# A change to a kernel

A Trainium2 kernel in Tile for eight cores. Each change is traced through the code before it is run; then its result is given, and at the end why.

## The inputs

From the reference program:

~~~python
D_MODEL = 1024
BATCH = 1
SEQ = 1024
DEPTH = 1
HEAD_DIM = 64
SWA_Q_HEADS = 8
SWA_KV_HEADS = 2
SWA_GROUP = SWA_Q_HEADS // SWA_KV_HEADS
WINDOW = 128
SWA_BLOCK = 128
DIFF_HEADS = 4
DIFF_QBLOCK = 128
ROPE_THETA = 10000.0
N_EXPERTS = 32
TOP_K = 4
D_FF = D_MODEL
SWIGLU_LIMIT = 7.0
SWIGLU_ALPHA = 1.702
MOE_BLOCK = 128
RMS_EPS = 1e-5
SWA_Q_W = SWA_Q_HEADS * HEAD_DIM
SWA_KV_W = SWA_KV_HEADS * HEAD_DIM
DIFF_QK_W = DIFF_HEADS * 2 * HEAD_DIM
DIFF_V_W = DIFF_HEADS * 2 * HEAD_DIM
IN_SPLITS = (SWA_Q_W, SWA_KV_W, SWA_KV_W, DIFF_QK_W, DIFF_QK_W, DIFF_V_W, D_MODEL, D_MODEL)
IN_WIDTH = sum(IN_SPLITS)
kernel_name = "hybrid_swa_sink_diffattn_gated_moe"
_drawn_inputs = setup_float32
def setup_float32(seed: int = 0) -> dict:
    key = jax.random.key(0)
    ks = jax.random.split(key, 22)
    n = lambda k, shape, s: jax.random.normal(k, shape, jnp.float32) * s
    L, D, E, F = DEPTH, D_MODEL, N_EXPERTS, D_FF
    return {
        "x": n(ks[0], (BATCH, SEQ, D), 1.0),
        "attn_norm_g": 1.0 + n(ks[1], (L, D), 0.01),
        "w_in": n(ks[2], (L, D, IN_WIDTH), D ** -0.5),
        "b_in": n(ks[3], (L, IN_WIDTH), 0.02),
        "swa_sinks": n(ks[4], (L, SWA_Q_HEADS), 0.5),
        "diff_lambda_q1": n(ks[5], (L, HEAD_DIM), 0.1),
        "diff_lambda_k1": n(ks[6], (L, HEAD_DIM), 0.1),
        "diff_lambda_q2": n(ks[7], (L, HEAD_DIM), 0.1),
        "diff_lambda_k2": n(ks[8], (L, HEAD_DIM), 0.1),
        "diff_subln_g": 1.0 + n(ks[9], (L, 2 * HEAD_DIM), 0.01),
        "w_swa_out": n(ks[10], (L, SWA_Q_W, D), SWA_Q_W ** -0.5),
        "w_diff_out": n(ks[11], (L, DIFF_V_W, D), DIFF_V_W ** -0.5),
        "w_o": n(ks[12], (L, D, D), D ** -0.5),
        "ffn_norm_g": 1.0 + n(ks[13], (L, D), 0.01),
        "router_w": n(ks[14], (L, D, E), D ** -0.5),
        "router_b": n(ks[15], (L, E), 0.01),
        "w1": n(ks[16], (L, E, D, 2 * F), D ** -0.5),
        "b1": n(ks[17], (L, E, 2 * F), 0.01),
        "w2": n(ks[18], (L, E, F, D), F ** -0.5),
        "b2": n(ks[19], (L, E, D), 0.01),
        "final_norm_g": 1.0 + n(ks[20], (D,), 0.01),
    }
def setup_float32(seed=0):
    import zlib
    import numpy as np
    out = dict(_drawn_inputs(seed))
    spreads = {}
    factors = {'swa_sinks': 7.391,
     'diff_lambda_q1': 29.08,
     'diff_subln_g': 7.894,
     'b1': 8.0,
     'b2': 46.537,
     'final_norm_g': 200.0,
     'ffn_norm_g': 2.922,
     'router_b': 8.872}
    for name, (base, spread) in spreads.items():
        noise = np.random.default_rng([zlib.crc32(name.encode()), seed]).standard_normal(out[name].shape)
        drawn = base * np.exp(spread * noise) if base else spread * noise
        out[name] = __import__('jax').numpy.asarray(drawn.astype(out[name].dtype))
    for name, factor in factors.items():
        out[name] = (out[name] * factor).astype(out[name].dtype)
    return out
def setup_inputs():
    return {k: jnp.asarray(v).astype(jnp.bfloat16) for k, v in setup_float32(0).items()}
~~~

## The kernel

This version passes the check below. Parts that the changes do not touch are left out, as marked.

~~~python
import math
import ml_dtypes
import numpy as np
import concourse.bass as bass
from concourse import mybir
F32 = mybir.dt.float32
BF16 = mybir.dt.bfloat16
FP16 = mybir.dt.float16
U32 = mybir.dt.uint32
I32 = mybir.dt.int32
ACT = mybir.ActivationFunctionType
ALU = mybir.AluOpType
AX = mybir.AxisListType
SEQ = 1024
D = 1024
# ... lines 16 to 30 stand in the diff
    inv = 10000.0 ** (-np.arange(0, 64, 2, dtype=np.float32) / 64)
    ang = pos[:, None] * inv[None, :].astype(np.float32)
    c, s = np.cos(ang).T, np.sin(ang).T
    c64 = np.concatenate([c, c], 0)
    s64 = np.concatenate([-s, s], 0)
    tab = np.stack([np.concatenate([c64, c64], 0), np.concatenate([s64, s64], 0)], 1)
    return tab.astype(np.float16)
def _consts():
    i = np.arange(128)
    ident = np.eye(128)
# ... lines 41 to 44 left out
    tri = (i[:, None] < i[None, :]).astype(np.float64)
    ones = np.ones((128, 128))
    iota = np.broadcast_to(np.arange(128)[None, :], (128, 128))
    return np.concatenate([ident, perm, tri, ones, iota], 1).astype(np.float16)
# ... lines 49 to 53 left out
def _f_consts():
    p = np.arange(128)[:, None]
    thr = np.broadcast_to(np.array([128.0 * j for j in range(NT)] + [1e9])[None, :], (128, NT + 1))
    tokid = np.arange(NT)[None, :] * 128 + p
    return np.concatenate([thr, tokid, p, SEQ + p, -(SEQ + p)], 1).astype(np.float32)
def kernel(tc, ins, outs):
    nc = tc.nc
    out = outs[0]
    pid = nc.partition_id()
# ... lines 63 to 69 left out
    hdram = nc.dram_tensor("h_all", [SEQ, D], FP16)
    ydram = nc.dram_tensor("y_part", [SEQ + 128, D], BF16)
    from contextlib import ExitStack
    with ExitStack() as stk:
        cp = stk.enter_context(tc.sbuf_pool(name="consts", bufs=1))
# ... lines 75 to 84 left out
        def psC(shape):
            return psp[0].tile(shape, F32, name="psC", tag="C", bufs=nbuf["C"])
        def dep(i, on):
            if on is not None:
                tc.add_manual_dep(i.ins, on.ins.name, mybir.DependencyInfo(mybir.DependencyClass.Sync, mybir.DependencyReason.DATA), reason="prefetch order")
# ... lines 90 to 99 left out
        ident = cst[:, 0:128]
        perm = cst[:, 128:256]
        tri = cst[:, 256:384]
        ones = cst[:, 384:512]
        iota = cst[:, 512:640]
# ... lines 105 to 118 left out
        gall = cp.tile([128, NT, 32], F32, name="gall")
# ... lines 120 to 146 left out
        for h in range(2):
            hs = slice(h * 512, (h + 1) * 512)
            xn = wk.tile([128, 512], FP16, name="xn", tag="xn")
            nc.vector.scalar_tensor_tensor(xn[:], xl[:, hs], r1[:, 0:1], gat[:, hs], op0=ALU.mult, op1=ALU.mult)
            for k in range(4):
                nc.tensor.transpose(tp[:, h * 512 + k * 128 : h * 512 + (k + 1) * 128], xn[:, k * 128 : (k + 1) * 128], ident)
            nc.scalar.copy(hm[:].rearrange("p k c -> p (k c)")[:, hs], tp[:, hs])
        with tc.collective(replica_groups=GROUPS, shared_outs=[hA[:]], sems=2) as cc:
            incs = []
            for h in range(2):
                ks = slice(4 * h, 4 * h + 4)
# ... lines 158 to 160 left out
        mark = ap.tile([128, 1], FP16, name="mark")
        after_ag = nc.vector.tensor_copy(mark[:], hA[:, 7, 7, 127:128])
        bqf = ap.tile([128, 2], F32, name="bqf")
        dep(nc.vector.tensor_scalar(bqf[:, 0:1], bqk[:, 0:1], 0.125, None, op0=ALU.mult), after_ag)
        dep(nc.vector.tensor_copy(bqf[:, 1:2], bqk[:, 1:2]), after_ag)
        tab = ap.tile([128, 2, SEQ], FP16, name="tab")
        dep(nc.sync.dma_start(out=tab[:], in_=tab_d[:, :, :]), after_ag)
        dep(nc.sync.dma_start(out=wvg[:, :, 0:128], in_=wcols(1792 + (pid // 2) * 128, 128)), after_ag)
        dep(nc.sync.dma_start(out=wvg[:, :, 128:192], in_=wcols(640 + (pid // 4) * 64, 64)), after_ag)
        dep(nc.sync.dma_start(out=wvg[:, :, 192:320], in_=wcols(2304 + pid * 128, 128)), after_ag)
        dep(nc.sync.dma_start(out=wvg[:, :, 320:448], in_=wcols(3328 + pid * 128, 128)), after_ag)
# ... lines 172 to 177 left out
        dep(nc.gpsimd.dma_start(out=sink[:], in_=ins["swa_sinks"][0, bass.ds(pid, 1)].partition_broadcast(128)), after_ag)
        lamv = mp.tile([128, 4, 64], BF16, name="lamv")
        for i, k in enumerate(("diff_lambda_q1", "diff_lambda_q2", "diff_lambda_k1", "diff_lambda_k2")):
            dep(nc.gpsimd.dma_start(out=lamv[:, i, :], in_=ins[k][0].partition_broadcast(128)), after_ag)
        fc = cp.tile([128, 2 * NT + 4], F32, name="fc")
        dep(nc.gpsimd.dma_start(out=fc[:], in_=tok_d[:, :]), after_ag)
        thr = fc[:, 0 : NT + 1]
        tokid = fc[:, NT + 1 : 2 * NT + 1]
        prow = fc[:, 2 * NT + 1 : 2 * NT + 2]
        dum = fc[:, 2 * NT + 2 : 2 * NT + 3]
        ndum = fc[:, 2 * NT + 3 : 2 * NT + 4]
        sinkf = ap.tile([128, 1], F32, name="sinkf")
        nc.vector.tensor_copy(sinkf[:], sink[:])
        half = pid % 2
        w1t, w2t = {}, {}
        pend = []
        after = [after_ag]
        def big(**kw):
            i = nc.sync.dma_start(**kw)
# ... lines 197 to 213 stand in the diff
        wo = mp.tile([128, 8, D], BF16, name="wo")
        wsd = mp.tile([128, 8, D], BF16, name="wsd")
        big(out=wsd[:, 0:4, :], in_=ins["w_swa_out"][0].rearrange("(k p) c -> p k c", p=128))
        big(out=wsd[:, 4:8, :], in_=ins["w_diff_out"][0].rearrange("(k p) c -> p k c", p=128))
        for i in range(2):
            big(out=wo[:, i * 4 : (i + 1) * 4, :], in_=ins["w_o"][0, i * 512 : (i + 1) * 512, :].rearrange("(k p) c -> p k c", p=128))
        gsub = mp.tile([128, 128], BF16, name="gsub")
        dep(nc.gpsimd.dma_start(out=gsub[:], in_=ins["diff_subln_g"][0].partition_broadcast(128)), after_ag)
        gfin = cp.tile([128, D], BF16, name="gfin")
# ... lines 223 to 229 left out
        dep(nc.gpsimd.dma_start(out=ydram[:, :].rearrange("(t p) f -> p t f", p=128), in_=zt[:].to_broadcast([128, 9, D])), after_ag)
# ... lines 231 to 235 left out
        for k2 in range(2):
            for i, w in enumerate((wq, wkk)):
# ... lines 238 to 240 left out
        for i in range(2):
            pa = pas[i]
            q0 = ap.tile([128, SEQ], FP16, name=f"q0_{i}", tag="q0")
            qr = ap.tile([128, SEQ], FP16, name=f"qr_{i}")
            pr = psA()
            for h in range(2):
                hs = slice(h * 512, (h + 1) * 512)
                nc.scalar.activation(q0[:, hs], pa[:, hs], ACT.Identity, bias=bqf[:, i : i + 1], scale=(0.125 if i == 0 else 1.0))
                nc.tensor.matmul(pr[:, hs], lhsT=perm, rhs=q0[:, hs], start=True, stop=True)
                ta = wk.tile([128, 512], FP16, name="ta", tag="ta")
                nc.vector.tensor_tensor(ta[:], q0[:, hs], tab[:, 0, hs], op=ALU.mult)
                tb = wk.tile([128, 512], FP16, name="tb", tag="tb")
                nc.vector.tensor_tensor(tb[:], pr[:, hs], tab[:, 1, hs], op=ALU.mult)
                nc.vector.tensor_tensor(qr[:, hs], ta[:], tb[:], op=ALU.add)
            qk.append(qr)
        qT, kT = qk
        qx = ap.tile([65, SEQ], FP16, name="qx")
        kx = ap.tile([65, SEQ], FP16, name="kx")
# ... lines 259 to 261 left out
        V = ap.tile([128, NT, 194], FP16, name="V")
# ... lines 263 to 276 left out
        def maxima(n):
            kn = (n + 1) * 128
            S = psA()
# ... lines 280 to 312 left out
        for n in range(NT):
            nc.tensor.matmul(pm[0:65, n * 128 : (n + 1) * 128], lhsT=nmz[:, n, :], rhs=ident, start=True, stop=True)
# ... lines 315 to 317 left out
        for n in range(NT):
            nc.tensor.matmul(pm[0:1, n * 128 : (n + 1) * 128], lhsT=nmb[:, 8 + n : 9 + n], rhs=ident, start=True, stop=True)
        nc.vector.tensor_copy(nmr[:, 0:512], pm[0:1, 0:512])
        nc.scalar.copy(nmr[:, 512:1024], pm[0:1, 512:1024])
        es = ap.tile([128, 8], F32, name="es")
        nc.scalar.activation(es[:], nmb[:, 8:16], ACT.Exp, bias=sinkf[:, 0:1])
        snd = ap.tile([128, NT, 192], FP16, name="snd")
        rcv = mp.tile([128, NT, 192], FP16, name="rcv")
        one1 = ones[0:1, :]
        PT, PT2 = [], []
        for j in range(NT):
            q0_, w_ = j * 128, (NT - j) * 128
            S = psA()
            for c0 in range(0, w_, 512):
                c1 = min(w_, c0 + 512)
                nc.tensor.matmul(S[:, c0:c1], lhsT=kx[:, q0_ : q0_ + 128], rhs=qx[:, q0_ + c0 : q0_ + c1], start=True, stop=(c0 > 0))
                if c0 == 0:
                    nc.tensor.matmul(S[:, 0:128], lhsT=ident, rhs=mTcp[:, 0:128], start=False, stop=True)
            P = ap.tile([128, w_], FP16, name=f"PT{j}")
# ... lines 337 to 342 left out
            nc.tensor.matmul(S2[:, 0:w2_], lhsT=ident, rhs=mTcp[:, 0:w2_], start=False, stop=True)
            P = ap.tile([128, w2_], FP16, name=f"PS{j}")
# ... lines 345 to 348 left out
            if u == 0:
                po = psC([128, 2, 194])
# ... lines 351 to 354 left out
            if u == 1:
                nn = slice(n - 1, n + 1)
                den = wk.tile([128, 2, 2], F32, name="den", tag="den")
                nc.vector.tensor_copy(den[:, :, 0], po[:, :, 128])
                nc.vector.tensor_tensor(den[:, :, 1], po[:, :, 193], es[:, nn], op=ALU.add)
                nc.vector.reciprocal(den[:], den[:])
                nc.vector.tensor_tensor(snd[:, nn, 0:128], po[:, :, 0:128], den[:, :, 0:1].to_broadcast([128, 2, 128]), op=ALU.mult)
                nc.vector.tensor_tensor(snd[:, nn, 128:192], po[:, :, 129:193], den[:, :, 1:2].to_broadcast([128, 2, 64]), op=ALU.mult)
        with tc.collective(replica_groups=GROUPS, shared_outs=[rcv[:]], sems=1) as cc:
            (rs_,) = cc.sems
# ... lines 365 to 371 stand in the diff
        mark2 = mq.tile([128, 1], FP16, name="mark2")
# ... lines 373 to 379 stand in the diff
        dep(nc.gpsimd.dma_start(out=b2s[:], in_=ins["b2"][0]), after_a2a)
        wp2a = stk.enter_context(tc.sbuf_pool(name="wexp3", bufs=1, reuse_waits="tile"))
        after[0] = after_a2a
        pend.clear()
        load_expert(wp, 2, 2)
        load_expert(wp2a, 3, 3)
        lp = mq.tile([128, 2, 64], F32, name="lp")
        nc.vector.tensor_tensor(lp[:], lamv[:, 0:2, :], lamv[:, 2:4, :], op=ALU.mult)
        ls = mq.tile([128, 2], F32, name="ls")
        nc.vector.tensor_reduce(ls[:], lp[:], axis=AX.X, op=ALU.add)
        le = mq.tile([128, 2], F32, name="le")
        nc.scalar.activation(le[:], ls[:], ACT.Exp)
        nlam = mq.tile([128, 1], F32, name="nlam")
        nc.vector.tensor_tensor(nlam[:], le[:, 1:2], le[:, 0:1], op=ALU.subtract)
# ... lines 394 to 410 stand in the diff
        osw = mq.tile([128, 512], FP16, name="osw")
        nc.vector.tensor_copy(osw[:].rearrange("p (r f) -> p r f", r=8), rcv[:, :, 128:192])
        obq = mq.tile([128, 128], F32, name="obq", tag="obq", bufs=2)
        oss = mq.tile([128, 4], F32, name="oss")
        for h in range(4):
            nc.scalar.activation(obq[:], ob[:, h, :], ACT.Square, accum_out=oss[:, h : h + 1])
        orr = rstd_of(mq, oss[:], 128, 4, "on")
        obn = mq.tile([128, 4, 128], FP16, name="obn")
        for h in range(4):
            nc.vector.scalar_tensor_tensor(obn[:, h, :], ob[:, h, :], orr[:, h : h + 1], gs8[:], op0=ALU.mult, op1=ALU.mult)
        tp = psB()
        for j in range(4):
            nc.tensor.transpose(tp[:, j * 128 : (j + 1) * 128], osw[:, j * 128 : (j + 1) * 128], ident)
        oT = mq.tile([128, 1024], FP16, name="oT")
        nc.scalar.copy(oT[:, 0:512], tp[:, 0:512])
        tp = psB()
        for j in range(4):
            nc.tensor.transpose(tp[:, j * 128 : (j + 1) * 128], obn[:, j, :], ident)
        nc.scalar.copy(oT[:, 512:1024], tp[:, 0:512])
        mT = mq.tile([128, 1024], FP16, name="mT")
        for h in range(2):
            hs = slice(h * 512, (h + 1) * 512)
            rr_ = slice(4 * h, 4 * h + 4)
# ... lines 434 to 437 left out
            m1 = mq.tile([128, 4, 128], F32, name="m1", tag="m1", bufs=2)
            nc.vector.tensor_tensor(m1[:], pya[:, 0:512].rearrange("p (r f) -> p r f", r=4), sgr[:, rr_, 0:128], op=ALU.mult)
            m2 = mq.tile([128, 4, 128], F32, name="m2", tag="m2", bufs=2)
            nc.vector.tensor_tensor(m2[:], pya[:, 512:1024].rearrange("p (r f) -> p r f", r=4), sgr[:, rr_, 128:256], op=ALU.mult)
            mb_ = mq.tile([128, 4, 128], FP16, name="mb_", tag="mb_", bufs=2)
            nc.vector.tensor_tensor(mb_[:], m1[:], m2[:], op=ALU.add)
            tp = psB()
            for k in range(4):
                nc.tensor.transpose(tp[:, k * 128 : (k + 1) * 128], mb_[:, k, :], ident)
            nc.scalar.copy(mT[:, hs], tp[:, 0:512])
        po = psA()
        ss2 = mq.tile([128, 2], F32, name="ss2")
        sq = mq.tile([128, D], BF16, name="sq")
        for h in range(2):
            hs = slice(h * 512, (h + 1) * 512)
            for k in range(8):
                nc.tensor.matmul(po[:, hs], lhsT=mT[:, k * 128 : (k + 1) * 128], rhs=wo[:, k, hs], start=(k == 0), stop=(k == 7))
            nc.vector.tensor_tensor(x2[:, hs], po[:, hs], xl[:, hs], op=ALU.add)
            nc.scalar.activation(sq[:, hs], x2[:, hs], ACT.Square, accum_out=ss2[:, h : h + 1])
        ssx = mq.tile([128, 1], F32, name="ssx")
        nc.vector.tensor_tensor(ssx[:], ss2[:, 0:1], ss2[:, 1:2], op=ALU.add)
        r2 = rstd_of(mq, ssx[:], D, 1, "n2")
        h2b = mq.tile([128, D], FP16, name="h2b")
        h2T = mq.tile([128, D], FP16, name="h2T")
        pl = psC([128, 32])
        tp = psB()
        for h in range(2):
            hs = slice(h * 512, (h + 1) * 512)
            nc.vector.scalar_tensor_tensor(h2b[:, hs], x2[:, hs], r2[:, 0:1], gff[:, hs], op0=ALU.mult, op1=ALU.mult)
            for k in range(4 * h, 4 * h + 4):
                nc.tensor.transpose(tp[:, k * 128 : (k + 1) * 128], h2b[:, k * 128 : (k + 1) * 128], ident)
# ... lines 469 to 471 left out
        lg = mq.tile([128, 32], F32, name="lg")
        nc.vector.tensor_tensor(lg[:], pl[:], rb[:], op=ALU.add)
        t8 = mq.tile([128, 8], F32, name="t8")
        nc.vector.max(t8[:], lg[:])
        nmx = mq.tile([128, 1], F32, name="nmx")
        nc.vector.tensor_scalar(nmx[:], t8[:, 0:1], -1.0, None, op0=ALU.mult)
        ex = mq.tile([128, 32], F32, name="ex")
        nc.scalar.activation(ex[:], lg[:], ACT.Exp, bias=nmx[:, 0:1])
        em = mq.tile([128, 32], F32, name="em")
        es4 = mq.tile([128, 1], F32, name="es4")
        nc.vector.scalar_tensor_tensor(em[:], lg[:], t8[:, 3:4], ex[:], op0=ALU.is_ge, op1=ALU.mult, accum_out=es4[:])
        re4 = mq.tile([128, 1], F32, name="re4")
        nc.vector.reciprocal(re4[:], es4[:])
        G = mq.tile([128, 32], F32, name="G")
        nc.vector.tensor_scalar(G[:], em[:], re4[:, 0:1], None, op0=ALU.mult)
        with tc.collective(replica_groups=GROUPS, shared_outs=[gall[:], hdram[:, :]], sems=2) as cc:
            sa, sb = cc.sems
            ib = cc.remote_dma_broadcast_einops(hdram[:, :], h2b[:], remote_sem=sb, repeat="R p f -> S (R p) f")
            ia = cc.remote_dma_broadcast_einops(gall[:], G[:], remote_sem=sa, repeat="R p f -> S p R f")
            cc.wait_inc(sa, ia, acquire=[gall[:]])
            cc.wait_inc(sb, ib, acquire=[hdram[:, :]])
        Gb = mq.tile([128, 32], FP16, name="Gb")
        nc.vector.tensor_copy(Gb[:], G[:])
        tpg = psB()
        nc.tensor.transpose(tpg[0:32, 0:128], Gb[:], ident)
        GT = mq.tile([32, 128], FP16, name="GT")
# ... lines 498 to 501 left out
        nc.vector.tensor_tensor(x2[:], x2[:], pb[:], op=ALU.add)
        fstk.close()
        wp2 = stk.enter_context(tc.sbuf_pool(name="wexp2", bufs=1, reuse_waits="tile"))
        mstk = stk.enter_context(ExitStack())
        dp = mstk.enter_context(tc.sbuf_pool(name="disp", bufs=1))
        mk = mstk.enter_context(tc.sbuf_pool(name="moe", bufs=2))
        pstk.close()
# ... lines 509 to 515 stand in the diff
        nc.tensor.matmul(pp[:], lhsT=tri, rhs=mb[:], start=True, stop=False)
        for kt in range(NT - 1):
            n = NT - 1 - kt
            nc.tensor.matmul(pp[:, :, kt + 1 :], lhsT=ones, rhs=mb[:, :, kt : kt + 1].to_broadcast([128, NE, n]), start=False, stop=(kt == NT - 2))
        pc = psC([128, NE])
        for kt in range(NT):
# ... lines 522 to 568 stand in the diff
            xgt = mk.tile([128, D], FP16, name="xgt", tag=tag, bufs=bufs)
            last_g[0] = nc.gpsimd.indirect_dma_start(
                out=xgt[:], out_offset=None, in_=hdram[:, :],
                in_offset=bass.IndirectOffsetOnAxis(ap=ix, axis=0),
            )
            return xgt
        def up(xgt, tag, bufs=2):
            xT = mk.tile([128, 8, 128], FP16, name="xT", tag=tag, bufs=bufs)
            tp = psB()
            for k in range(8):
                nc.tensor.transpose(tp[:, k * 128 : (k + 1) * 128], xgt[:, k * 128 : (k + 1) * 128], ident)
            nc.scalar.copy(xT[:].rearrange("p k c -> p (k c)"), tp[:])
            return xT
        sgb = dp.tile([128, 1], F32, name="sgb")
        nc.vector.memset(sgb[:], 7.0 * 1.702)
        def glu(aT, j, rg, sgm, ud):
            tt = mk.tile([128, 128], F32, name="tt", tag="tt")
            nc.vector.scalar_tensor_tensor(tt[:], ud[:], -6.0, sgm[:], op0=ALU.max, op1=ALU.mult)
            nc.vector.scalar_tensor_tensor(aT[:, j, :], rg[:], -7.0, tt[:], op0=ALU.add, op1=ALU.mult)
        def first(key, b1v, xT):
            aT = mk.tile([128, 4, 128], FP16, name="aT", tag="aT")
            fin = []
            for j in range(4):
                pg = psC([128, 2, 128])
                for i in range(2):
                    for k in range(8):
                        nc.tensor.matmul(pg[:, i, :], lhsT=w1t[key][:, k, i * 512 + j * 128 : i * 512 + (j + 1) * 128], rhs=xT[:, k, :], start=(k == 0), stop=(k == 7))
                rg = mk.tile([128, 128], F32, name="rg", tag="rg", bufs=3)
                nc.scalar.activation(rg[:], pg[:, 0, :], ACT.Relu, bias=b1v(j), scale=-1.0)
                sgm = mk.tile([128, 128], F32, name="sgm", tag="sgm", bufs=3)
                nc.scalar.activation(sgm[:], rg[:], ACT.Sigmoid, bias=sgb[:, 0:1], scale=-1.702)
                ud = mk.tile([128, 128], F32, name="ud", tag="ud", bufs=3)
                nc.vector.tensor_scalar(ud[:], pg[:, 1, :], b1v(4 + j), 8.0, op0=ALU.add, op1=ALU.min)
                fin.append((rg, sgm, ud))
                if j > 0:
                    glu(aT, j - 1, *fin[j - 1])
            glu(aT, 3, *fin[3])
            return aT
        def second(key, aT, gcol, icol):
            py = psA()
            for k in range(4):
                for h in range(2):
                    nc.tensor.matmul(py[:, h * 512 : (h + 1) * 512], lhsT=aT[:, k, :], rhs=w2t[key][:, k, h * 512 : (h + 1) * 512], start=(k == 0), stop=(k == 3))
            ys = mk.tile([128, D], BF16, name="ys", tag="ys")
            nc.scalar.mul(ys[:, 0:512], py[:, 0:512], gcol)
            nc.vector.tensor_scalar(ys[:, 512:1024], py[:, 512:1024], gcol, None, op0=ALU.mult)
            nc.gpsimd.indirect_dma_start(
                out=ydram[:, :],
                out_offset=bass.IndirectOffsetOnAxis(ap=icol, axis=0),
                in_=ys[:],
                in_offset=None,
                compute_op=ALU.add,
            )
        xg = {}
        def pre(e, b):
            xg[e, b] = gather(idxg[:, e, b : b + 1], f"xg{b}")
            return last_g[0]
        with tc.manual_schedule(engines={mybir.EngineType.PE, mybir.EngineType.DVE, mybir.EngineType.Activation, mybir.EngineType.Pool}):
            nc.vector.scalar_tensor_tensor(posm[:], pp[:], 1.0, mb[:], op0=ALU.add, op1=ALU.mult)
# ... lines 628 to 635 stand in the diff
            pre(0, 1)
            ro[1] = onehot(1)
            index(1, ro[1])
            pre(1, 0)
            after[0] = pre(1, 1)
# ... lines 641 to 722 stand in the diff
                    load_expert(wp, 6 + e, e)
# ... lines 724 to 730 stand in the diff
                if o + 2 < NO:
                    xo[o + 2] = gather(its[o + 2][1][:, 1:2], f"xg{o % 2}")
                aT = first(key, lambda j: bo[:, j : j + 1], xT)
                xn_ = up(xo[o + 1], f"xT{(o + 1) % 2}") if o + 1 < NO else None
                second(key, aT, t[:, 3:4], u[:, 2:3])
                with tc.If(nov > o + 1):
                    if o + 1 < NO:
# ... lines 738 to 744 stand in the diff
                            nc.vector.tensor_scalar(ctr[:], ctr[:], 1.0, None, op0=ALU.add)
                            load_expert(wp, "ol", 0, row=er, ld=nc.sync.dma_start)
                            aT = first("ol", lambda j: bo[:, j : j + 1], up(gather(u[:, 1:2], "roh"), "xTl", 1))
                            second("ol", aT, t[:, 3:4], u[:, 2:3])
            with tc.If(nov > 0):
                over(0, xTo)
# ... lines 751 to 753 left out
        nc.vector.tensor_copy(identb[:], ident)
# ... lines 755 to 763 left out
        py = psA()
        for h in range(2):
            hs = slice(h * 512, (h + 1) * 512)
            for r in range(NT):
                nc.tensor.matmul(py[:, hs], lhsT=identb[:], rhs=yr[h][:, r, :], start=(r == 0), stop=(r == NT - 1))
            nc.vector.tensor_tensor(x2[:, hs], x2[:, hs], py[:, hs], op=ALU.add)
            nc.scalar.activation(sq[:, hs], x2[:, hs], ACT.Square, accum_out=ss3[:, h : h + 1])
        ssy = ep.tile([128, 1], F32, name="ssy")
        nc.vector.tensor_tensor(ssy[:], ss3[:, 0:1], ss3[:, 1:2], op=ALU.add)
# ... lines 773 to 775 left out
        for h in range(2):
            hs = slice(h * 512, (h + 1) * 512)
            nc.vector.scalar_tensor_tensor(fo[h][:], x2[:, hs], r3[:, 0:1], gfin[:, hs], op0=ALU.mult, op1=ALU.mult)
# ... lines 779 to 784 left out
~~~

## The check

Each version is built for the chip and then run in the instruction-level simulator with its race detector on. The run must end, and the outputs must be finite and agree with the reference within bounds. A version can fail by a data race, a semaphore race, a deadlock, NaN or inf, wrong values, a read of memory that it has not written, or a refusal by the build. The simulator fills memory that was never written with NaN and refuses most reads of bytes that still belong to an earlier tile. Tile gives a tile its slot at its first write; tiles of one tag take their slots in the order in which the code first writes them, while other ready work may be reordered; a deadlock over slots is found when the kernel is built.

## Change 1, to the kernel above

~~~diff
--- before.py
+++ after.py
@@ -16,15 +16,14 @@
 NT = 8
 EPS = 1e-5
 NE = 8
+NX = 32
 NEG = -1.0e30
 GROUPS = [list(range(8))]
 def input_shard_spec():
     ax = ("core_a", "core_b", "hbm")
     return {
         "x": (None, ax, None),
-        "w1": (None, ax[:2], None, None),
-        "b1": (None, ax[:2], None),
-        "w2": (None, ax[:2], ax[2], None),
+        "w2": (None, None, ax[2], None),
     }
 def _tables():
     pos = np.arange(SEQ, dtype=np.float32)
@@ -197,17 +196,19 @@
             dep(i, pend[-2] if len(pend) >= 2 else after[0])
             pend.append(i)
             return i
+        own = (pid // 2) * NE
         def load_expert(pool, key, slot, row=None, ld=big):
             w1t[key] = pool.tile([128, 8, 1024], BF16, name=f"w1_{key}", tag=f"w1_{slot}")
             w2t[key] = pool.tile([128, 4, 1024], BF16, name=f"w2_{key}", tag=f"w2_{slot}")
             w1d, w2d = ins["w1"][0], ins["w2"][0]
+            rs = bass.ds(own + key if row is None else row, 1)
             for i in range(2):
                 cs = bass.ds(i * 1024 + half * 512, 512)
-                src = (w1d[key][:, cs] if row is None else w1d[bass.ds(row, 1), :, cs].rearrange("a d c -> (a d) c")).rearrange("(k p) c -> p k c", p=128)
+                src = w1d[rs, :, cs].rearrange("a d c -> (a d) c").rearrange("(k p) c -> p k c", p=128)
                 for u in range(2):
                     us = slice(u * 4, u * 4 + 4)
                     ld(out=w1t[key][:, us, i * 512 : (i + 1) * 512], in_=src[:, us, :])
-            src = (w2d[key] if row is None else w2d[bass.ds(row, 1)].rearrange("a d c -> (a d) c")).rearrange("(k p) c -> p k c", p=128)
+            src = w2d[rs].rearrange("a d c -> (a d) c").rearrange("(k p) c -> p k c", p=128)
             for u in range(2):
                 us = slice(u * 2, u * 2 + 2)
                 ld(out=w2t[key][:, us, :], in_=src[:, us, :])
@@ -365,7 +366,7 @@
             inc = cc.remote_dma_broadcast_einops(rcv[:], snd[:], remote_sem=rs_, rearrange="R P S F -> S P R F")
             cc.wait_inc(rs_, inc, acquire=[rcv[:]])
         keep = psA()
-        for i in range(32):
+        for i in range(12):
             nc.tensor.matmul(keep[:, 0:512], lhsT=ident, rhs=PT[0][:, 0:512], start=True, stop=True)
         astk.close()
         mq = fstk.enter_context(tc.sbuf_pool(name="mixs", bufs=1, side="right"))
@@ -373,7 +374,7 @@
         after_a2a = nc.vector.tensor_copy(mark2[:], rcv[:, 7, 191:192])
         gff = mq.tile([128, D], BF16, name="gff")
         dep(nc.gpsimd.dma_start(out=gff[:], in_=ins["ffn_norm_g"][0].partition_broadcast(128)), after_a2a)
-        b1r = mq.tile([NE, 1024], BF16, name="b1r")
+        b1r = mq.tile([NX, 1024], BF16, name="b1r")
         for i in range(2):
             dep(nc.gpsimd.dma_start(out=b1r[:, i * 512 : (i + 1) * 512], in_=ins["b1"][0][:, bass.ds(i * 1024 + half * 512, 512)]), after_a2a)
         b2s = mq.tile([32, D], BF16, name="b2s")
@@ -394,17 +395,19 @@
         nc.vector.tensor_scalar(nlam[:], nlam[:], -lam_init, None, op0=ALU.add)
         gs8 = mq.tile([128, 128], F32, name="gs8")
         nc.vector.tensor_scalar(gs8[:], gsub[:], 1.0 - lam_init, None, op0=ALU.mult)
+        b1x = cp.tile([128, 8, NX], F32, name="b1x")
         b1f = cp.tile([128, 8, NE], F32, name="b1f")
-        b1h = mq.tile([NE, 1024], F32, name="b1h")
+        b1h = mq.tile([NX, 1024], F32, name="b1h")
         nc.vector.tensor_copy(b1h[:], b1r[:])
-        identf = mq.tile([NE, NE], F32, name="identf")
-        nc.vector.tensor_copy(identf[:], ident[0:NE, 0:NE])
+        identf = mq.tile([NX, NX], F32, name="identf")
+        nc.vector.tensor_copy(identf[:], ident[0:NX, 0:NX])
         tpb = psA()
         for j in range(8):
-            nc.tensor.transpose(tpb[:, j * NE : (j + 1) * NE], b1h[:, j * 128 : (j + 1) * 128], identf[:])
-        nc.vector.tensor_copy(b1f[:].rearrange("p j e -> p (j e)"), tpb[:, 0 : 8 * NE])
-        nc.vector.tensor_scalar(b1f[:, 4:8, :], b1f[:, 4:8, :], 1.0, None, op0=ALU.add)
-        nc.vector.tensor_scalar(b1f[:, 0:4, :], b1f[:, 0:4, :], -1.0, 7.0, op0=ALU.mult, op1=ALU.add)
+            nc.tensor.transpose(tpb[:, j * NX : (j + 1) * NX], b1h[:, j * 128 : (j + 1) * 128], identf[:])
+        nc.vector.tensor_copy(b1x[:].rearrange("p j e -> p (j e)"), tpb[:, 0 : 8 * NX])
+        nc.vector.tensor_scalar(b1x[:, 4:8, :], b1x[:, 4:8, :], 1.0, None, op0=ALU.add)
+        nc.vector.tensor_scalar(b1x[:, 0:4, :], b1x[:, 0:4, :], -1.0, 7.0, op0=ALU.mult, op1=ALU.add)
+        nc.vector.tensor_copy(b1f[:], b1x[:, :, bass.ds(own, NE)])
         rd = rcv[:].rearrange("p (h c) f -> p h c f", c=2)
         ob = mq.tile([128, 4, 128], F32, name="ob")
         nc.vector.scalar_tensor_tensor(ob[:], rd[:, :, 1, 0:128], nlam[:, 0:1], rd[:, :, 0, 0:128], op0=ALU.mult, op1=ALU.add)
@@ -509,7 +512,7 @@
         psp[0] = pstk.enter_context(tc.psum_pool(name="psm", bufs=2))
         nbuf.update(A=1, C=4)
         g4 = dp.tile([128, NE, NT], F32, name="g4")
-        nc.vector.tensor_copy(g4[:], gall[:, :, bass.ds((pid // 2) * NE, NE)].rearrange("p t e -> p e t"))
+        nc.vector.tensor_copy(g4[:], gall[:, :, bass.ds(own, NE)].rearrange("p t e -> p e t"))
         mb = dp.tile([128, NE, NT], FP16, name="mb")
         nc.vector.tensor_scalar(mb[:], g4[:], 0.0, None, op0=ALU.is_gt)
         pp = psC([128, NE, NT])
@@ -522,47 +525,34 @@
             nc.tensor.matmul(pc[:], lhsT=ones, rhs=mb[:, :, kt], start=(kt == 0), stop=(kt == NT - 1))
         cnt = dp.tile([128, NE], F32, name="cnt")
         posm = dp.tile([128, NE, NT], F32, name="posm")
-        ge = dp.tile([128, NE, NT, NT + 1], F32, name="ge")
-        bsum = dp.tile([128, NE, NT], F32, name="bsum")
+        ge = dp.tile([128, NE, NT, 3], F32, name="ge")
         rr = dp.tile([128, NE, NT], F32, name="rr")
-        boh = dp.tile([128, NE, NT, NT], F32, name="boh")
-        bv2 = dp.tile([128, NE, NT, NT, 2], FP16, name="bv2")
-        idxf = dp.tile([128, NE, NT], F32, name="idxf")
-        idxd = dp.tile([128, NE, NT], F32, name="idxd")
-        gate = dp.tile([128, NE, NT], F32, name="gate")
+        boh = dp.tile([128, NE, NT, 2], F32, name="boh")
+        bv2 = dp.tile([128, NE, NT, 2, 2], FP16, name="bv2")
+        idxd = dp.tile([128, NE, 2], F32, name="idxd")
+        gate = dp.tile([128, NE, 2], F32, name="gate")
         idxg = dp.tile([128, NE, 2], U32, name="idxg")
         idxs = dp.tile([128, NE, 2], U32, name="idxs")
-        val = dp.tile([128, NE, NT], F32, name="val")
-        rb_ = dp.tile([128, NT], F32, name="rb_")
-        def prep(e0, e1):
-            ne = e1 - e0
-            es = slice(e0, e1)
-            nk = ne * NT
-            def fl(t):
-                return t[:, es].rearrange("p e t -> p (e t)")
-            gev = ge[:, es].rearrange("p e t b -> p (e t) b")
-            nc.vector.tensor_tensor(gev, fl(posm).unsqueeze(2).to_broadcast([128, nk, NT + 1]), thr.unsqueeze(1).to_broadcast([128, nk, NT + 1]), op=ALU.is_ge)
-            nc.vector.tensor_reduce(fl(bsum), gev[:, :, 1:NT], axis=AX.X, op=ALU.add)
-            nc.vector.scalar_tensor_tensor(fl(rr), fl(bsum), -128.0, fl(posm), op0=ALU.mult, op1=ALU.add)
-            bo = boh[:, es].rearrange("p e t b -> p (e t) b")
-            nc.vector.tensor_tensor(bo, gev[:, :, 0:NT], gev[:, :, 1 : NT + 1], op=ALU.subtract)
-            for e in range(e0, e1):
-                nc.vector.tensor_tensor(bv2[:, e, :, :, 0], boh[:, e], tokid.unsqueeze(2).to_broadcast([128, NT, NT]), op=ALU.mult)
-            nc.vector.tensor_tensor(bv2[:, es].rearrange("p e t b v -> p (e t) b v")[:, :, :, 1], bo, fl(g4).unsqueeze(2).to_broadcast([128, nk, NT]), op=ALU.mult)
+        val = dp.tile([128, NE, 2], F32, name="val")
+        rb_ = dp.tile([128, 2], F32, name="rb_")
         def onehot(e):
-            prep(e, e + 1)
+            pe, gv = posm[:, e, :], ge[:, e]
+            nc.vector.tensor_tensor(gv, pe.unsqueeze(2).to_broadcast([128, NT, 3]), thr[:, 0:3].unsqueeze(1).to_broadcast([128, NT, 3]), op=ALU.is_ge)
+            nc.vector.scalar_tensor_tensor(rr[:, e], gv[:, :, 1], -128.0, pe, op0=ALU.mult, op1=ALU.add)
+            nc.vector.tensor_tensor(boh[:, e], gv[:, :, 0:2], gv[:, :, 1:3], op=ALU.subtract)
+            nc.vector.tensor_tensor(bv2[:, e, :, :, 0], boh[:, e], tokid.unsqueeze(2).to_broadcast([128, NT, 2]), op=ALU.mult)
+            nc.vector.tensor_tensor(bv2[:, e, :, :, 1], boh[:, e], g4[:, e].unsqueeze(2).to_broadcast([128, NT, 2]), op=ALU.mult)
             roh = mk.tile([128, NT, 128], FP16, name="roh", tag="roh")
             for kt in range(NT):
                 nc.vector.tensor_scalar(roh[:, kt, :], iota, rr[:, e, kt : kt + 1], None, op0=ALU.is_equal)
             return roh
         def index(e, roh):
-            pi = psC([128, NT, 2])
+            pi = psC([128, 2, 2])
             for kt in range(NT):
                 nc.tensor.matmul(pi[:], lhsT=roh[:, kt, :], rhs=bv2[:, e, kt], start=(kt == 0), stop=(kt == NT - 1))
-            nc.vector.tensor_copy(idxg[:, e, :], pi[:, 0:2, 0])
-            nc.vector.tensor_copy(idxf[:, e, :], pi[:, :, 0])
+            nc.vector.tensor_copy(idxg[:, e, :], pi[:, :, 0])
             nc.vector.tensor_tensor(idxd[:, e, :], pi[:, :, 0], val[:, e, :], op=ALU.add)
-            nc.vector.tensor_copy(idxs[:, e, :], idxd[:, e, 0:2])
+            nc.vector.tensor_copy(idxs[:, e, :], idxd[:, e, :])
             nc.vector.tensor_scalar(gate[:, e, :], pi[:, :, 1], -1.0, None, op0=ALU.mult)
         last_g = [None]
         def gather(ix, tag="xg", bufs=2):
@@ -628,8 +618,8 @@
             nc.vector.tensor_scalar(posm[:], posm[:], -1.0, None, op0=ALU.add)
             ro = {0: onehot(0)}
             nc.vector.tensor_copy(cnt[:], pc[:])
-            nc.vector.tensor_scalar(rb_[:], thr[:, 0:NT], prow[:, 0:1], None, op0=ALU.add)
-            nc.vector.tensor_tensor(val[:], cnt[:].unsqueeze(2).to_broadcast([128, NE, NT]), rb_[:].unsqueeze(1).to_broadcast([128, NE, NT]), op=ALU.is_gt)
+            nc.vector.tensor_scalar(rb_[:], thr[:, 0:2], prow[:, 0:1], None, op0=ALU.add)
+            nc.vector.tensor_tensor(val[:], cnt[:].unsqueeze(2).to_broadcast([128, NE, 2]), rb_[:].unsqueeze(1).to_broadcast([128, NE, 2]), op=ALU.is_gt)
             nc.vector.tensor_scalar(val[:], val[:], ndum[:, 0:1], dum[:, 0:1], op0=ALU.mult, op1=ALU.add)
             index(0, ro[0])
             pre(0, 0)
@@ -641,82 +631,146 @@
             pend.clear()
             for e in range(4, 6):
                 load_expert(wp2, e, e)
-            jb = dp.tile([128, NE, NT], F32, name="jb")
-            nc.vector.tensor_tensor(jb[:], cnt[:].unsqueeze(2).to_broadcast([128, NE, NT]), thr[:, 0:NT].unsqueeze(1).to_broadcast([128, NE, NT]), op=ALU.is_gt)
             nbi = dp.tile([128, NE], I32, name="nbi")
-            nc.vector.tensor_copy(nbi[:], jb[:, :, 1])
+            nc.vector.tensor_scalar(nbi[:], cnt[:], 128.0, None, op0=ALU.is_gt)
             two = [nc.values_load(nbi[0:1, e : e + 1], min_val=0, max_val=1) for e in range(NE)]
             xT0 = up(xg[0, 0], "xT0")
             ro[2] = onehot(2)
-            NB2 = NT - 2
-            NJ = NE * NB2
-            ordm = dp.tile([128, NJ], F32, name="ordm")
-            eov = dp.tile([128, NE, NB2], F32, name="eov")
-            nc.vector.tensor_copy(eov[:], iota[:, 0:NE].unsqueeze(2).to_broadcast([128, NE, NB2]))
-            act = dp.tile([128, NJ], F32, name="act")
-            nc.vector.tensor_copy(act[:].rearrange("p (e b) -> p e b", e=NE), jb[:, :, 2:NT])
+            NO = 4
+            NW = 48
+            gx = gall[:].rearrange("p t e -> p e t")
+            mx = dp.tile([128, NX, NT], FP16, name="mx")
+            ovp = dp.tile([128, NX, NT], F32, name="ovp")
+            cx = dp.tile([128, NX], F32, name="cx")
+            jx = dp.tile([128, NX, NT], F32, name="jx")
+            nbx = dp.tile([128, NX], F32, name="nbx")
+            nov_x = dp.tile([128, NX], F32, name="nov_x")
+            cums = [dp.tile([128, 16 + NX], F32, name=f"cum{i}") for i in range(2)]
+            stx = dp.tile([128, NX], F32, name="stx")
+            lev = dp.tile([128, 4], F32, name="lev")
+            cap = dp.tile([128, 4, NW], F32, name="cap")
+            tot = dp.tile([128, NW], F32, name="tot")
+            few = dp.tile([128, NW], F32, name="few")
+            wst = dp.tile([128, 1], F32, name="wst")
+            npr = dp.tile([128, 4], F32, name="npr")
+            spr = dp.tile([128, 4], F32, name="spr")
+            mine = dp.tile([128, 4], F32, name="mine")
             novi = dp.tile([128, 1], I32, name="novi")
-            def order():
-                cur = act
-                sft = 1
-                while sft < NJ:
-                    nx = dp.tile([128, NJ], F32, name=f"cum{sft}")
-                    nc.vector.tensor_copy(nx[:, 0:sft], cur[:, 0:sft])
-                    nc.vector.tensor_tensor(nx[:, sft:], cur[:, sft:], cur[:, 0 : NJ - sft], op=ALU.add)
-                    cur = nx
-                    sft *= 2
-                nc.vector.tensor_tensor(ordm[:], cur[:], act[:], op=ALU.mult)
-                nc.vector.tensor_scalar(ordm[:], ordm[:], -1.0, None, op0=ALU.add)
-                nc.vector.tensor_copy(novi[:], cur[:, NJ - 1 : NJ])
-            om = ordm[:].rearrange("p (e b) -> p e b", e=NE)
+            og = dp.tile([128, NO], F32, name="og")
+            bvo = dp.tile([128, NT, 3], FP16, name="bvo")
+            for c in cums:
+                nc.gpsimd.memset(c[:, 0:16], 0.0)
+            nc.gpsimd.memset(spr[:, 0:1], 0.0)
+            nc.gpsimd.memset(bvo[:, :, 2], 1.0)
+            nc.gpsimd.tensor_copy(bvo[:, :, 0], tokid)
+            ce = cums[1][:, 16:]
+            def counts():
+                nc.vector.tensor_scalar(mx[:], gx, 0.0, None, op0=ALU.is_gt)
+                pp = psC([128, NX, NT])
+                nc.tensor.matmul(pp[:], lhsT=tri, rhs=mx[:], start=True, stop=False)
+                for kt in range(NT - 1):
+                    n = NT - 1 - kt
+                    nc.tensor.matmul(pp[:, :, kt + 1 :], lhsT=ones, rhs=mx[:, :, kt : kt + 1].to_broadcast([128, NX, n]), start=False, stop=(kt == NT - 2))
+                pc = psC([128, NX])
+                for kt in range(NT):
+                    nc.tensor.matmul(pc[:], lhsT=ones, rhs=mx[:, :, kt], start=(kt == 0), stop=(kt == NT - 1))
+                return pp, pc
+            def order(pp, pc):
+                nc.vector.tensor_copy(cx[:], pc[:])
+                nc.vector.scalar_tensor_tensor(ovp[:], pp[:], 1.0, mx[:], op0=ALU.add, op1=ALU.mult)
+                nc.vector.tensor_tensor(jx[:], cx[:].unsqueeze(2).to_broadcast([128, NX, NT]), thr[:, 0:NT].unsqueeze(1).to_broadcast([128, NX, NT]), op=ALU.is_gt)
+                nc.vector.tensor_reduce(nbx[:], jx[:], axis=AX.X, op=ALU.add)
+                nc.vector.tensor_scalar(nov_x[:], nbx[:], -2.0, 0.0, op0=ALU.add, op1=ALU.max)
+                nc.vector.tensor_copy(cums[0][:, 16:], nov_x[:])
+                nc.vector.tensor_scalar(nbx[:], nbx[:], 2.0, 1.0, op0=ALU.min, op1=ALU.max)
+                nc.vector.tensor_reduce(lev[:], nbx[:].rearrange("p (q e) -> p q e", q=4), axis=AX.X, op=ALU.add)
+                for i in range(5):
+                    a, b = cums[i % 2], cums[(i + 1) % 2]
+                    nc.vector.tensor_tensor(b[:, 16:], a[:, 16:], a[:, 16 - (1 << i) : 16 + NX - (1 << i)], op=ALU.add)
+                nc.vector.tensor_tensor(stx[:], ce, nov_x[:], op=ALU.subtract)
+                nc.vector.tensor_scalar(stx[:], stx[:], 128.0, -257.0, op0=ALU.mult, op1=ALU.add)
+                nc.vector.tensor_tensor(ovp[:], ovp[:], stx[:].unsqueeze(2).to_broadcast([128, NX, NT]), op=ALU.add)
+                nc.vector.tensor_scalar(lev[:], lev[:], 9.0, None, op0=ALU.max)
+                nc.vector.tensor_tensor(cap[:], iota[:, 0:NW].unsqueeze(1).to_broadcast([128, 4, NW]), lev[:].unsqueeze(2).to_broadcast([128, 4, NW]), op=ALU.subtract)
+                nc.vector.tensor_scalar(cap[:], cap[:], 0.0, None, op0=ALU.max)
+                nc.vector.tensor_reduce(tot[:], cap[:].rearrange("p q w -> p w q"), axis=AX.X, op=ALU.add)
+                nc.vector.tensor_scalar(few[:], tot[:], cums[1][:, 15 + NX : 16 + NX], None, op0=ALU.is_lt)
+                nc.vector.tensor_reduce(wst[:], few[:], axis=AX.X, op=ALU.add)
+                nc.vector.tensor_scalar(npr[:], lev[:], -1.0, wst[:, 0:1], op0=ALU.mult, op1=ALU.add)
+                nc.vector.tensor_scalar(npr[:], npr[:], 0.0, None, op0=ALU.max)
+                for q in range(3):
+                    nc.vector.tensor_tensor(spr[:, q + 1 : q + 2], spr[:, q : q + 1], npr[:, q : q + 1], op=ALU.add)
+                nc.vector.tensor_copy(mine[:, 0:1], spr[:, bass.ds(pid // 2, 1)])
+                nc.vector.tensor_copy(mine[:, 1:2], npr[:, bass.ds(pid // 2, 1)])
+                nc.vector.tensor_tensor(mine[:, 2:3], cums[1][:, 15 + NX : 16 + NX], mine[:, 0:1], op=ALU.subtract)
+                nc.vector.tensor_tensor(mine[:, 3:4], mine[:, 2:3], mine[:, 1:2], op=ALU.min)
+                nc.vector.tensor_scalar(novi[:], mine[:, 3:4], 0.0, None, op0=ALU.max)
+                nc.vector.tensor_scalar(og[:], iota[:, 0:NO], mine[:, 0:1], None, op0=ALU.add)
             def item_e(o, tag):
                 t = dp.tile([128, 4], F32, name=f"it{tag}", tag=f"it{tag}")
-                junk = dp.tile([128, NE, NB2], F32, name=f"jk{tag}", tag="jk")
-                nc.vector.scalar_tensor_tensor(junk[:], om, o, eov[:], op0=ALU.is_equal, op1=ALU.mult, accum_out=t[:, 0:1])
+                junk = dp.tile([128, NX], F32, name=f"jk{tag}", tag="jk")
+                nc.vector.tensor_scalar(junk[:], ce, o, None, op0=ALU.is_le)
+                nc.vector.tensor_reduce(t[:, 0:1], junk[:], axis=AX.X, op=ALU.add)
+                nc.vector.tensor_scalar(t[:, 0:1], t[:, 0:1], NX - 1.0, None, op0=ALU.min)
                 u = dp.tile([128, 3], U32, name=f"iu{tag}", tag=f"iu{tag}")
                 nc.vector.tensor_copy(u[:, 0:1], t[:, 0:1])
-                er = nc.values_load(u[0:1, 0:1].bitcast(I32), engines=(mybir.EngineType.SP,), min_val=0, max_val=NE - 1)
+                er = nc.values_load(u[0:1, 0:1].bitcast(I32), engines=(mybir.EngineType.SP,), min_val=0, max_val=NX - 1)
                 return t, u, er
             def item(o, tag, t, u):
-                for i, tab in enumerate((idxf[:, :, 2:NT], idxd[:, :, 2:NT], gate[:, :, 2:NT])):
-                    junk = dp.tile([128, NE, NB2], F32, name=f"jk{tag}", tag="jk")
-                    nc.vector.scalar_tensor_tensor(junk[:], om, o, tab, op0=ALU.is_equal, op1=ALU.mult, accum_out=t[:, i + 1 : i + 2])
-                nc.vector.tensor_copy(u[:, 1:3], t[:, 1:3])
-                sel = dp.tile([128, NE], F32, name=f"is{tag}", tag="is")
-                nc.vector.tensor_scalar(sel[:], eov[:, :, 0], t[:, 0:1], None, op0=ALU.is_equal)
-                bm = dp.tile([128, 8, NE], F32, name=f"ib{tag}", tag="ib")
-                nc.vector.tensor_tensor(bm[:], b1f[:], sel[:].unsqueeze(1).to_broadcast([128, 8, NE]), op=ALU.mult)
+                sel = dp.tile([128, NX], F32, name=f"is{tag}", tag="is")
+                nc.vector.tensor_scalar(sel[:], iota[:, 0:NX], t[:, 0:1], None, op0=ALU.is_equal)
+                big3 = dp.tile([128, NT, NX], F32, name=f"ib{tag}", tag="ib")
+                rg8 = dp.tile([128, 2, NT], F32, name=f"ig{tag}", tag="ig")
                 bo = dp.tile([128, 8], F32, name=f"io{tag}", tag=f"io{tag}")
-                nc.vector.tensor_reduce(bo[:], bm[:], axis=AX.X, op=ALU.add)
+                selb = sel[:].unsqueeze(1).to_broadcast([128, 8, NX])
+                for src, dst in ((ovp[:].rearrange("p e t -> p t e"), rg8[:, 0]), (gall[:], rg8[:, 1]), (b1x[:], bo[:])):
+                    nc.vector.tensor_tensor(big3[:], src, selb, op=ALU.mult)
+                    nc.vector.tensor_reduce(dst, big3[:], axis=AX.X, op=ALU.add)
+                m128 = dp.tile([128, 1], F32, name=f"im{tag}", tag="im")
+                nc.vector.tensor_scalar(m128[:], o, -128.0, None, op0=ALU.mult)
+                nc.vector.tensor_scalar(rg8[:, 0], rg8[:, 0], m128[:, 0:1], None, op0=ALU.add)
+                nc.vector.tensor_copy(bvo[:, :, 1], rg8[:, 1])
+                roh = mk.tile([128, NT, 128], FP16, name="roh", tag="roh")
+                for kt in range(NT):
+                    nc.vector.tensor_scalar(roh[:, kt, :], iota, rg8[:, 0, kt : kt + 1], None, op0=ALU.is_equal)
+                pi = psC([128, 3])
+                for kt in range(NT):
+                    nc.tensor.matmul(pi[:], lhsT=roh[:, kt, :], rhs=bvo[:, kt, :], start=(kt == 0), stop=(kt == NT - 1))
+                nc.vector.tensor_copy(u[:, 1:2], pi[:, 0:1])
+                nc.vector.tensor_scalar(t[:, 1:2], pi[:, 2:3], ndum[:, 0:1], dum[:, 0:1], op0=ALU.mult, op1=ALU.add)
+                nc.vector.tensor_tensor(t[:, 2:3], pi[:, 0:1], t[:, 1:2], op=ALU.add)
+                nc.vector.tensor_copy(u[:, 2:3], t[:, 2:3])
+                nc.vector.tensor_scalar(t[:, 3:4], pi[:, 1:2], -1.0, None, op0=ALU.mult)
                 return bo
-            NO = 4
             def slot_pool(sl):
                 return wp if sl < 3 else (wp2a if sl == 3 else wp2)
             xo, its = {}, {}
             for e in range(NE):
-                if e == 6:
-                    for o in range(NO):
-                        t, u, er = ites[o]
-                        its[o] = t, u, item(float(o), str(o), t, u)
                 aT = first(e, lambda j: b1f[:, j, e : e + 1], xT0)
                 xT1 = up(xg[e, 1], "xT1")
+                if 3 <= e < 3 + NO:
+                    o = e - 3
+                    t, u, er = ites[o]
+                    its[o] = t, u, item(og[:, o : o + 1], str(o), t, u)
+                with tc.If(two[e] > 0):
+                    aT1 = first(e, lambda j: b1f[:, j, e : e + 1], xT1)
+                    second(e, aT1, gate[:, e, 1:2], idxs[:, e, 1:2])
+                if e == 0:
+                    ppx = counts()
                 if e + 2 < NE:
                     index(e + 2, ro[e + 2])
                     pre(e + 2, 0)
                     pre(e + 2, 1)
-                if e + 1 < NE:
-                    xT0 = up(xg[e + 1, 0], "xT0")
                 if e >= NE - 2:
                     o = e - NE + 2
                     xo[o] = gather(its[o][1][:, 1:2], f"xg{o % 2}")
+                if e + 1 < NE:
+                    xT0 = up(xg[e + 1, 0], "xT0")
                 second(e, aT, gate[:, e, 0:1], idxs[:, e, 0:1])
-                with tc.If(two[e] > 0):
-                    aT = first(e, lambda j: b1f[:, j, e : e + 1], xT1)
-                    second(e, aT, gate[:, e, 1:2], idxs[:, e, 1:2])
                 if e == 0:
-                    order()
+                    order(*ppx)
                 if e == 1:
-                    ites = [item_e(float(o), str(o)) for o in range(NO)]
+                    ites = [item_e(og[:, o : o + 1], str(o)) for o in range(NO)]
                 if e + 3 < NE:
                     ro[e + 3] = onehot(e + 3)
                 if e < 2:
@@ -724,7 +778,7 @@
                 elif e < 2 + NO:
                     load_expert(slot_pool(e), f"o{e - 2}", e, row=ites[e - 2][2])
             xTo = up(xo[0], "xT0")
-            nov = nc.values_load(novi[0:1, 0:1], min_val=0, max_val=NJ)
+            nov = nc.values_load(novi[0:1, 0:1], min_val=0, max_val=NW)
             def over(o, xT):
                 key = f"o{o}"
                 t, u, bo = its[o]
@@ -738,7 +792,7 @@
                         over(o + 1, xn_)
                     else:
                         ctr = dp.tile([128, 1], F32, name="ctr")
-                        nc.vector.memset(ctr[:], float(NO))
+                        nc.vector.tensor_scalar(ctr[:], mine[:, 0:1], float(NO), None, op0=ALU.add)
                         with tc.For_i(NO, nov, 1) as i:
                             t, u, er = item_e(ctr[:, 0:1], "l")
                             bo = item(ctr[:, 0:1], "l", t, u)
~~~

### Trace

1. Hunks in order.
   - H1: `NX = 32`; the `w1` and `b1` shard specs go; `w2` is split only over `hbm`.
   - H2: `load_expert` indexes `w1`/`w2` by `own + key` or by `row`.
   - H3: `keep` runs 12 trips instead of 32.
   - H4: `b1r` has 32 rows.
   - H5: `b1x` [128,8,32] goes in `cp`; `b1h` and `identf` widen; `b1f` becomes a slice of `b1x`.
   - H6: `g4` uses `own`.
   - H7: the block tables shrink to two blocks; `prep` goes; `pi` is [128,2,2].
   - H8: `val` and `rb_` have two blocks.
   - H9: overflow is ordered over 32 experts. New are `counts`, `bvo`, tags `ig` and `im`, and another `roh` user; `order`, `item_e` and `item` are rewritten. The second-block `If` moves before `second(e, aT, …)`.
   - H10 and H11: `nov` is bounded by `NW`; `ctr` starts at the core's first item plus 4.

2. Weights. Do shapes agree with the new sharding? `w2` over `hbm` leaves [32,512,1024] per core, so `w2d[rs]` flattens to 512 rows and k=4, matching `w2t` [128,4,1024]. `w1d[rs, :, cs]` gives 1024×512, k=8, matching `w1t`. `own` is 0, 8, 16 or 24 and key at most 7, so the row is at most 31. String keys such as `"o0"` always carry `row`, so `own + key` is not evaluated for them. Shapes and range both fit.

3. `keep` and b1. `keep` has no printed reader, and 12 matmuls only shorten it. `b1r` takes 32×512 twice. Eight fp32 transposes of [32,128] with a [32,32] identity fill columns 0..255 of `tpb`: 1024 bytes, inside one 2 KiB bank. `b1x` is written whole before the `b1f` slice is read. The affine (+1, and 7−b) is applied before the slice, so both tables carry it.

4. Two-block index. `thr[:, 0:3]` is 0, 128, 256. Position 5 gives ge 1,0,0, boh 1,0 and rr 5. Position 130 gives 1,1,0, boh 0,1 and rr 2. Position 300 gives boh 0,0 and rr 172, matching no iota entry. A non-member (−1) gives rr −1, no match. `pi`, `val`, `idxd`, `gate`, `idxg` and `idxs` all have two blocks now, and no `idxf` reader remains in the printed lines. `nbi` is now cnt > 128, the same value as the old `jb[:, :, 1]`.

5. `counts`. `pp` is 32×8 fp32 = 1024 bytes, one bank. The first matmul uses `start=True` over all 256 columns; later ones add to columns kt+1 on, at most 32×7 = 224 columns. By the Trainium skill's PSUM page, only the starting matmul clears bits, so the rest accumulate. `pc` is a separate psC tile. Could the two held C slots starve the four? Between `counts` and `order` at e=0 only `index(2)` takes a C slot; `up` uses psB and `second` uses psA. That makes three live at most, and the pg tiles of `first` are released by their ACT and DVE readers earlier in the order.

6. Prefix sum. `cums` hold 16 pad columns and 32 values. Shifts 1, 2, 4, 8, 16 read from columns 15, 14, 12, 8, 0, all within the pad zeroed by `nc.gpsimd.memset(c[:, 0:16], 0.0)`. Buffers go 0→1, 1→0, 0→1, 1→0, 0→1, ending in `cums[1]`, which is `ce`. Each trip writes `b[:, 16:]` while reading the other tile, so no input is overwritten.

7. Allocation of items. `lev` is a sum of eight values in 1..2, floored at 9, so 9..16. `tot[w]` grows with w; at 47 it is at least 4×31 = 124. With 1024 tokens and four choices, overflow is at most about 24 blocks. Thus `wst` is the first w with enough room, and the four `npr` sum to at least the total. `spr` column 0 is memset; columns 1..3 follow in order. `novi` = max(0, min(total − start, n)), so the core pairs cover each item once. The bound 48 holds. `mine[:, 0:4]` is written column by column before each read.

8. Item positions. A member has ovp = pos + 1 + 128·start − 257 = 128·start + pos − 256. For start 2, pos 390, item 3 this gives 256+390−256−384 = 6: row 6 of that expert's second overflow block. Position below 256 gives a negative value for every item of its expert; a non-member gives at most −257. `item_e` counts `ce <= o`, which is the containing expert, clamped to 31. An unused item past the total selects expert 31, with rr negative everywhere: valid 0, token 0, index SEQ+p. Its gather is in range, and `second` sits behind `nov`.

9. Item output. `bvo` columns: token and 1.0 written by Pool, gate by DVE per item. All three are written before the matmul. Token numbers to 1023 are exact in FP16 and PSUM sums in fp32. `t[:, 1:2]` is 0 or SEQ+p, `t[:, 2:3]` the scatter row, `t[:, 3:4]` the negated gate; `u[:, 1:2]` the gather row. These are what `second(key, aT, t[:, 3:4], u[:, 2:3])` and the gathers read. Each DVE op has at most one PSUM tensor input, as the Trainium skill's PSUM page requires, and Pool touches only SBUF.

10. `roh` slots (two, by the pool). At e=3 `ro[5]` is live; item 0 takes the slot of `ro[4]`, read by `index(4)` at e=2. Then `index(5)` frees the other before `onehot(6)`. At e=5 `ro[7]` is live with item 2's tile; at e=6 only item 3. In the loop, one item tile and one `gather(…, "roh")` need both slots, each [128,1024] FP16. No cycle.

11. The moved `If`. `aT` stays live across it and `aT1` takes the second `aT` slot, read by its `second` inside. The next `first` reuses freed slots. Expert e's weights are read by both blocks before `load_expert` reuses slot e at the end of the trip. At e=6 `xo[0]` shares tag xg0 with the unread `xg[7, 0]`, but `xg[6, 0]` was transposed at e=5, so one slot is free. Items 0..3 come at e=3..6, before their gathers at e=6 onward. `ites` at e=1 follows `order` at e=0.

12. Bytes in `dp`. Removed: ge 1536, boh 1536, bv2 1536, about 1150 from the old cums, and bsum, idxf, jb, ordm, eov, act and others. Added: ovp 1024, jx 1024, the `ib` tile 1024 (was 256), cap 768, mx 512, cums 384 and smaller ones, about 6 KiB; net shrinkage. `cp` gains 1 KiB for `b1x`. In the mix phase that is growth of about 1.1 KiB against a total that cannot be formed from the printed lines.

13. Ownership. Does handing an expert's block to another pair spoil the sum? The gating table `gall` is shared, so all cores order alike, and the printed end adds `yr` over all eight r. The move of bytes into `yr` is in left-out lines. Partial sums land on the right token rows either way.

14. No certain fault was found. The riskiest new access is the item index built from `ovp` and `ce`; it is closed by the offset line `128.0, -257.0` and the clamp to `NX - 1.0`. Remaining doubt is the 1 KiB in `cp` and the dynamic slices on `spr` and `b1x`. The forecast is a pass.

Verdict before the run: it passes the check (chance of passing: 81 in 100).

### Result

The version passed the check.

## Why change 1 passed

A near version deadlocked:

~~~text
concourse.bass_interp.DeadlockException: Deadlock detected!
Tile psC_1385 (needed by I-1383, BassTileConditionalBlock from kernel.py::757) is waiting for a slot of tag 'C' of pool 'psm' (bufs=4); only 2 of that tag's slots are held (by psC_1365, psC_1374), but this control-flow block can't start until as many are free as its body uses.
Tile w1_6_1598 (needed by I-1600, InstDMACopy from kernel.py::195) is waiting for a slot of tag 'w1_0' of pool 'wexp' (bufs=1); all of that tag's slots are held by w1_0_218.
If the tiles on a line above must be live at the same time, raise bufs= for their tag or give some of them another tag.
[cut]
~~~

From that version to this one:

~~~diff
--- before.py
+++ after.py
@@ -749,6 +749,4 @@
                 aT = first(e, lambda j: b1f[:, j, e : e + 1], xT0)
                 xT1 = up(xg[e, 1], "xT1")
-                if e == 0:
-                    ppx = counts()
                 if 3 <= e < 3 + NO:
                     o = e - 3
@@ -758,4 +756,6 @@
                     aT1 = first(e, lambda j: b1f[:, j, e : e + 1], xT1)
                     second(e, aT1, gate[:, e, 1:2], idxs[:, e, 1:2])
+                if e == 0:
+                    ppx = counts()
                 if e + 2 < NE:
                     index(e + 2, ro[e + 2])
~~~

The likeliest break is slot pressure on PSUM tag `C`, which has four slots (`nbuf.update(A=1, C=4)`). `counts()` takes two through `psC([128, NX, NT])` and `psC([128, NX])`, and both stay held until `order(*ppx)` reads them late in trip e=0.

Here `ppx = counts()` follows the block `with tc.If(two[e] > 0):`. While the pair is held, only `index(e + 2, ro[e + 2])` asks for a C tile, which makes three. `up` uses psB and `second` uses psA, so `order` is reached and frees the pair before the next trip's `first` and `If`.

The near version called `counts()` before that block. The block's body runs `first`, which makes four psC tiles. The message gives the deciding rule: the block "can't start until as many are free as its body uses", while `psC_1365` and `psC_1374` hold two. These are `ppx`: the numbers leave exactly eight between 1365 and 1374 and eight between 1374 and the block I-1383, which are the eight matmuls that `counts()` issues after each of its two tiles. The two readers that would free them are in `order`, after the block, so a cycle closes. The wait of `w1_6_1598` on `w1_0_218` is likely downstream: slot 0 is still needed by expert 0's unfinished work. The build finds this, so no program reaches a chip.

`item`, also ahead of the `If` at e=3 to 6, is harmless in this run: its `pi` is read within `item` itself.

The trace in hindsight. The forecast was right. Step 5 decided it: it counted two held C slots plus the one of `index(2)`, three of four. It did not state that an `If` block needs its body's slots free before it starts. Step 11 checked the moved `If` for `aT` and `xg`, not tag C, so the order of `If` and `counts()` went unremarked.

Step 7 is false in "overflow is at most about 24 blocks". Five experts allow 26, since 128×26 + 129×5 = 3973 of 4096 assignments; 26 is still under 124 and 48.

Step 13 rested on left-out lines for `yr`. The pass settles the doubts of step 14 over the 1 KiB in `cp` and the slices on `spr` and `b1x`, for the build and simulator.

To carry over. When a change keeps PSUM tiles live across other code, count the slots of their tag at every conditional block in between that does not use them: per the message, such a block can't start until as many slots are free as its body uses, so where the held tiles leave fewer than that, put their last readers before the block or their first writes after it, raise `bufs=` for their tag, or give some of them another tag.
